# A change to a kernel

A Trainium2 kernel in Tile. Each change is traced through the code before it is run; then its result is given, and at the end why.

## The inputs

From the reference program:

~~~python
D_MODEL = 1024
BATCH = 1
SEQ = 256
DEPTH = 1
CHUNK = 64
CONV_K = 4
GDN_HEADS = D_MODEL // 128
GDN_DK = 128
GDN_DV = 128
GDN_QK = GDN_HEADS * GDN_DK
GDN_V = GDN_HEADS * GDN_DV
GDN_CONV_CH = 2 * GDN_QK + GDN_V
SSD_P = 64
SSD_HEADS = D_MODEL // SSD_P
SSD_G = 2
SSD_N = 128
SSD_INNER = SSD_HEADS * SSD_P
SSD_BC = SSD_G * SSD_N
SSD_CONV_CH = SSD_INNER + 2 * SSD_BC
MIX_WIDTH = GDN_V + SSD_INNER
IN_WIDTH = GDN_CONV_CH + GDN_V + 2 * GDN_HEADS + SSD_INNER + SSD_CONV_CH + SSD_HEADS
N_EXPERTS = 32
TOP_K = 4
D_FF = D_MODEL
SWIGLU_ALPHA = 1.702
SWIGLU_LIMIT = 7.0
EXPERT_BLOCK = 128
EPS = 1e-6
kernel_name = "hybrid_gdn_ssd_moe_adaln_block"
_first_inputs = setup_inputs
_narrow_inputs = setup_inputs
~~~

The reference program's inputs, by name, type and shape:

~~~text
x: float32 [1, 256, 1024]
c: float32 [1, 1024]
ada_w: float32 [1, 1024, 6144]
ada_b: float32 [1, 6144]
norm1_g: float32 [1, 1024]
norm2_g: float32 [1, 1024]
w_in: float32 [1, 1024, 6688]
gdn_conv_w: float32 [1, 4, 3072]
gdn_a_log: float32 [1, 8]
gdn_dt_bias: float32 [1, 8]
gdn_norm_g: float32 [1, 128]
ssd_conv_w: float32 [1, 4, 1536]
ssd_conv_b: float32 [1, 1536]
ssd_a_log: float32 [1, 16]
ssd_dt_bias: float32 [1, 16]
ssd_d: float32 [1, 16]
ssd_norm_g: float32 [1, 1024]
w_out: float32 [1, 2048, 1024]
router_w: float32 [1, 1024, 32]
router_b: float32 [1, 32]
moe_w_gu: float32 [1, 32, 1024, 2048]
moe_b_gu: float32 [1, 32, 2048]
moe_w_down: float32 [1, 32, 1024, 1024]
moe_b_down: float32 [1, 32, 1024]
final_g: float32 [1024]
~~~

## The kernel

This version passes the check below. Parts that the changes do not touch are left out, as marked.

~~~python
from contextlib import ExitStack, nullcontext
import concourse.bass as bass
import concourse.tile as tile
from concourse import mybir
from concourse._compat import with_exitstack
import concourse._compat as _compat
def _warn_once_fixed(msg, *args, **kwargs):
    pass
_compat.warn_once_per_call_stack = _warn_once_fixed
_compat.log.warn_once_per_call_stack = _warn_once_fixed
try:
    import concourse.bass as _b
    _b.log.warn_once_per_call_stack = _warn_once_fixed
except Exception:
    pass
FT = mybir.dt.float32
I32 = mybir.dt.int32
BF = mybir.dt.bfloat16
FR = mybir.dt.float32r
AF = mybir.ActivationFunctionType
OP = mybir.AluOpType
PSUM = bass.MemoryType.PSUM
AX = mybir.AxisListType
D = 1024
KT = D // 128
SEQ = 256
NH = 8
NS = 16
NE = 32
EPS = 1e-6
CAP = 64
XCAP = 32
XMAX = (SEQ - CAP) // XCAP
RING = 8
SLOTS = ("w5", "w6", "w7", "w0", "w1", "g", "odd", "c", "hT", "s2", "s1", "even", "xd", "s3", "w2", "w3", "w4", "yh",
         "yl", "xT")
@with_exitstack
def trunk_kernel(ctx: ExitStack, tc: tile.TileContext, x, c, ada_w, ada_b, norm1_g, norm2_g, w_in,
                 gdn_conv_w, gdn_a_log, gdn_dt_bias, gdn_norm_g, ssd_conv_w, ssd_conv_b, ssd_a_log,
                 ssd_dt_bias, ssd_d, ssd_norm_g, w_out, router_w, router_b, moe_w_gu, moe_b_gu,
                 moe_w_down, moe_b_down, final_g, out, dbg=None, n_static=NE):
    nc = tc.nc
    V, S, T, G = nc.vector, nc.scalar, nc.tensor, nc.gpsimd
    dbg = dbg or {}
    def dump(name, ap):
        if name in dbg:
            nc.gpsimd.dma_start(dbg[name], ap)
    const = ctx.enter_context(tc.tile_pool(name="const", bufs=1))
    ring = ctx.enter_context(tc.tile_pool(name="ring", bufs=1, reuse_waits="tile"))
    front = ExitStack()
    gd = front.enter_context(tc.tile_pool(name="gdn", bufs=1))
    fr = front.enter_context(tc.tile_pool(name="front", bufs=1))
    fc = front.enter_context(tc.tile_pool(name="frontc", bufs=1))
    ps = front.enter_context(tc.tile_pool(name="psum", bufs=1, space=PSUM))
    ps2 = front.enter_context(tc.tile_pool(name="psum2", bufs=1, space=PSUM))
    def slot(tag, name, dt=FT, size=2048):
        return ring.tile([128, size], dt, name=name, tag=tag, bufs=1)
    last_load = [None]
    def load(src, shape, tag, chain=False, steps=1):
        w = slot(tag, "w")
        n = 1
        for s in shape:
            n *= s
        v = w[:, :n]
        if len(shape) == 2:
            v = v.rearrange("p (a b) -> p a b", a=shape[0])
        with tc.issue_after(last_load[0].ins) if chain and last_load[0] else nullcontext():
            for i in range(steps):
                c = slice(i * v.shape[1] // steps, (i + 1) * v.shape[1] // steps)
                last_load[0] = nc.sync.dma_start(v[:, c], src[:, c])
        return v
    gu_src = moe_w_gu.rearrange("o e (k p) n -> p (o e) k n", p=128)
    dn_src = moe_w_down.rearrange("o e (p k) n -> p (o e) k n", p=128)
    seq = [(e, i) for e in range(n_static) for i in range(12)]
    W = {}
    def fetch(n):
        while len(W) < min(n, len(seq)):
            e, i = seq[len(W)]
            src = gu_src[:, e, i] if i < 8 else dn_src[:, e, 2 * i - 16:2 * i - 14]
            W[e, i] = load(src, [2 * D] if i < 8 else [2, D], SLOTS[len(W) % len(SLOTS)], True,
                           2 if len(W) == len(seq) - 1 else 1)
    def pmm():
        return ps2.tile([128, 512], FT, name="mm", tag="mm", bufs=2)
    def pg():
        return ps.tile([128, 512], FT, name="g", tag="g", bufs=4)
    def piv():
        return ps2.tile([128, 2, 512], FT, name="iv", tag="iv", bufs=1)
    def ts(t):
        return slice(t * 128, t * 128 + 128)
    crows = fc.tile([8, 128], FT)
    nc.sync.dma_start(crows, c.rearrange("o (a p) -> (o a) p", p=128))
    ROW = {}
    def load_rows(tile_, col0, queue, what):
        r = 0
        for name, ap, n in what:
            queue.dma_start(tile_[r:r + n], ap.rearrange("o (a p) -> (o a) p", p=128))
            ROW[name] = col0 + r
            r += n
    rows = fc.tile([56, 128], FT)
    load_rows(rows, 0, nc.sync, (("n1", norm1_g, 8), ("ab", ada_b, 48)))
    xt = const.tile([128, 2, D], FT)
    nc.scalar.dma_start(xt, x.rearrange("b (t p) d -> p (b t) d", p=128))
# ... lines 103 to 107 left out
    def part(tag, off, shape):
        if tag not in parts:
            parts[tag] = slot(tag, "t_" + tag)
        n = 1
        for d in shape:
            n *= d
        v = parts[tag][:, off:off + n]
        names = "abcd"[:len(shape)]
        return v if len(shape) == 1 else v.rearrange("p (" + " ".join(names) + ") -> p " + " ".join(names),
                                                     **{k: d for k, d in zip(names[1:], shape[1:])})
    BC = part("s3", 0, [4, SEQ])
    nth = {}
    def turn(name, n=2):
        nth[name] = (nth.get(name, -1) + 1) % n
        return nth[name]
    taken = [0]
    def tmp(n, dt=FT):
        taken[0] += n
        v = scratch[:, taken[0] - n:taken[0]]
        return v if dt is FT else v.bitcast(dt)
    ji = tmp(128, I32)
    G.iota(ji, pattern=[[1, 128]], base=0, channel_multiplier=-1)
    pcol_i = tmp(64, I32)
    G.iota(pcol_i, pattern=[[0, 64]], base=0, channel_multiplier=1)
    l64 = tmp(64, I32)
    G.iota(l64, pattern=[[1, 64]], base=0, channel_multiplier=0)
    rows2 = fc.tile([48, 128], FT)
    load_rows(rows2, 64, nc.gpsimd, (("n2", norm2_g, 8), ("scb", ssd_conv_b, 12), ("sng", ssd_norm_g, 8),
                                     ("gng", gdn_norm_g, 1)))
    wbd = fc.tile([128, KT, 32], FT)
    nc.gpsimd.dma_start(wbd[:, :, 0:16], w_in[:, :, 4096:4112].rearrange("o (k p) n -> p (o k) n", p=128))
    nc.gpsimd.dma_start(wbd[:, :, 16:32], w_in[:, :, 6672:6688].rearrange("o (k p) n -> p (o k) n", p=128))
    prow = fc.tile([1, 96], FT)
    r0 = 0
    PR = {}
# ... lines 143 to 151 left out
    rw = fc.tile([128, KT, NE], FT)
    nc.gpsimd.dma_start(rw, router_w.rearrange("o (k p) e -> p (o k) e", p=128))
    g1b = fc.tile([128, D], FT)
    g2p = {cap: const.tile([128, D * cap // 128], FT, name=f"g2p{cap}") for cap in (CAP, XCAP)}
    ident = const.tile([128, 128], FT)
    V.tensor_scalar(ident, ji, 0.0, None, op0=OP.is_equal)
    incl = fc.tile([128, 128], FT)
    V.tensor_scalar(incl, ji, 0.0, None, op0=OP.is_ge)
    after_r = fc.tile([128, 128], FR, name="after")
    V.tensor_scalar(after_r, ji, 0.0, None, op0=OP.is_lt)
    after = after_r.bitcast(FT)
    before = fc.tile([128, 128], FT)
    V.tensor_scalar(before, ji, 0.0, None, op0=OP.is_gt)
    ones_r = fc.tile([128, 128], FR, name="ones")
    V.tensor_scalar(ones_r, ji, 0.0, 1.0, op0=OP.mult, op1=OP.add)
    ones = ones_r.bitcast(FT)
    half_r = fc.tile([128, 2, 128], FR, name="half")
# ... lines 169 to 173 left out
    colc = fc.tile([128, 4], FT)
# ... lines 175 to 178 left out
    quarter = fc.tile([128, 128], FT)
    V.memset(quarter, 0.0)
    for j in range(4):
        V.memset(quarter[32 * j:32 * j + 1], 1.0)
    s64 = tmp(64, I32)
    V.tensor_scalar(s64, pcol_i, 63, None, op0=OP.bitwise_and)
    x64 = tmp(64, I32)
    V.tensor_tensor(x64, l64, s64, op=OP.bitwise_xor)
    l64f = const.tile([128, 64], FT)
    V.tensor_copy(l64f, l64)
    s64f = tmp(64)
    V.tensor_copy(s64f, s64)
    x64f = tmp(64)
    V.tensor_copy(x64f, x64)
    incl64 = fc.tile([128, 64], FT)
    V.tensor_tensor(incl64, l64f, s64f, op=OP.is_ge)
    id64 = fc.tile([128, 64], FT)
    V.tensor_tensor(id64, l64f, s64f, op=OP.is_equal)
    lt64 = tmp(64)
    V.tensor_tensor(lt64, l64f, s64f, op=OP.is_lt)
    after_br = fc.tile([128, 128], FR, name="afterb")
    V.tensor_scalar(after_br, ones, 0.0, None, op0=OP.mult)
    after_b = after_br.bitcast(FT)
    V.tensor_copy(after_br[0:64, 0:64], after[0:64, 0:64])
    V.tensor_copy(after_br[64:128, 64:128], after[64:128, 64:128])
    mls = {}
    lvl = tmp(64)
    for b in (1, 2, 4, 8, 16, 32):
        V.tensor_scalar(lvl, x64f, float(b), None, op0=OP.is_ge)
        m = fc.tile([128, 64], FT, name=f"mls{b}")
        V.scalar_tensor_tensor(m, x64f, float(2 * b), lvl, op0=OP.is_lt, op1=OP.mult)
        mls[b] = m
        if b == 1:
            m1sl = fc.tile([128, 64], FT)
            V.tensor_tensor(m1sl, m, incl64, op=OP.mult)
        V.tensor_tensor(m, m, lt64, op=OP.mult)
    def rsqrt(v, shape, pool, name):
        y = pool.tile(shape, FT, name=name + "y")
        t = pool.tile(shape, FT, name=name + "t")
        yi = y.bitcast(I32)
        V.tensor_scalar(yi, v.bitcast(I32), 1, None, op0=OP.logical_shift_right)
        V.tensor_scalar(yi, yi, -1.0, float(0x5F3759DF), op0=OP.mult, op1=OP.add)
        for it in range(3):
            V.tensor_tensor(t, y, y, op=OP.mult)
            V.scalar_tensor_tensor(t, t, -0.5, v, op0=OP.mult, op1=OP.mult)
            V.scalar_tensor_tensor(y, t, 1.5, y, op0=OP.add, op1=OP.mult)
        return y
    cact = fc.tile([128, KT], FT)
    cth = fc.tile([128, KT], FT)
# ... lines 228 to 231 left out
    V.tensor_scalar(cact, cact, 0.5, None, op0=OP.mult)
    cols = fc.tile([128, 128], FT)
    def to_cols(r, n, c0):
        p = pg()
        T.transpose(p[:, :n], r[:n], ident[:n, :n])
        V.tensor_copy(cols[:, c0:c0 + n], p[:, :n])
    to_cols(rows, 56, 0)
    def col(name, n):
        return cols[:, ROW[name]:ROW[name] + n]
    A1 = fc.tile([128, KT], FT)
    sh1 = fc.tile([128, KT], FT)
    A2 = const.tile([128, KT], FT)
    sh2 = const.tile([128, KT], FT)
    def run_all(gen):
        for _ in gen:
            pass
    units, issued, done, oacc, free = [], [0], [0], [], set()
    class Job:
        def __init__(self, unit, i):
            self.unit, self.i = unit, i
        def mm(self, part):
            self.unit.mm(self, part)
            if part and self.i:
                self.unit.release()
        def post(self):
            self.unit.post(self)
    class Win:
        def __init__(self, c0, *use):
            self.c0, self.use = c0, use
            self.jobs = [Job(self, i) for i in range(2)]
        def load(self):
            self.w = load(win_src[:, :, self.c0:self.c0 + 256], [KT, 256], self.tag, self in loads[:10])
        def release(self):
            self.w = None
            issue(self.tag)
        def mm(self, job, part):
            if part == 0:
                job.p = pmm()[:, :SEQ]
            self.mm_k(job, range(part * KT // 2, (part + 1) * KT // 2))
        def mm_k(self, job, ks):
            for k in ks:
                T.matmul(job.p, self.w[:, k, ts(job.i)], hT[:, k], start=(k == 0), stop=(k == KT - 1))
        def post(self, job):
            self.use[job.i](job.p)
    class Ada:
        def __init__(self, c0, finish):
            self.c0, self.finish = c0, finish
            self.jobs = []
        def load(self):
            self.w = load(ada_src[:, :, self.c0:self.c0 + 256], [KT, 256], self.tag, self in loads[:10])
# ... lines 282 to 305 left out
    def ada_cols(u, dst):
        p = pg()
        for i in range(2):
            last = T.matmul(p[:, i:i + 1], u.a[:, ts(i)], u.over[:, 0:1], start=True, stop=True)
        V.tensor_tensor(dst, p[:, 0:2], col("ab", 48)[:, u.c0 // 128:u.c0 // 128 + 2], op=OP.add)
        return last
    def ada_rows(u, dst):
        p = pg()
        for i in range(2):
            T.matmul(p[:, :256], ones_r, u.parts[:, i], start=(i == 0), stop=(i == 1))
        for d, r in dst:
            V.tensor_tensor(d, d, p[r, :256], op=OP.add)
    class Wout:
        def __init__(self, nn, kp):
            self.nn, self.kp = nn, kp
            self.jobs = [Job(self, i) for i in range(2)]
        def load(self):
            self.w = load(wout_src[:, 4 * self.kp:4 * self.kp + 4, self.nn * 512:self.nn * 512 + 512], [4, 512], self.tag, True)
        def release(self):
            self.w = None
            issue(self.tag)
        def mm(self, job, t):
            k0 = 4 * self.kp + 2 * job.i
            if k0 == 0 and t == 0:
                if self.nn:
                    oacc.append([pmm(), pmm()])
                else:
                    p2 = piv()
                    oacc.append([p2[:, 0], p2[:, 1]])
            for i in range(2):
                k = k0 + i
                T.matmul(oacc[self.nn][t], ys[self.kp][:, k % 4, ts(t)], self.w[:, 2 * job.i + i], start=(k == 0),
                         stop=(k == 15))
        def post(self, job):
            if self.kp == 3 and job.i == 1:
                residual(self.nn)
    class Early:
        def __init__(self, tag):
            self.tag = tag
        def load(self):
            fetch(len(W) + 1)
    def issue(tag):
        free.add(tag)
        while issued[0] < len(loads) and loads[issued[0]].tag in free:
            u = loads[issued[0]]
            free.remove(u.tag)
            issued[0] += 1
            u.load()
# ... lines 354 to 357 left out
        def between():
            if sums:
                try:
                    next(sums[0][0])
                except StopIteration:
                    late.append([1, sums.pop(0)[1]])
# ... lines 364 to 386 left out
    def finish_ada(kind, c0, dst):
        u = Ada(c0, None)
        u.rows = kind is ada_rows
        u.finish = lambda: kind(u, dst)
        return u
# ... lines 392 to 404 left out
    def conv(p, wc, bias, dst):
        acc = part("c", 1024 + turn("cacc") * SEQ, [SEQ])
        S.activation(acc, p, AF.Identity, bias=(0.0 if bias is None else bias), scale=wc(3))
        for s in (1, 2, 3):
            V.scalar_tensor_tensor(acc[:, s:], p[:, :SEQ - s], wc(3 - s), acc[:, s:], op0=OP.mult, op1=OP.add)
        th = part("c", 512 + turn("cth") * SEQ, [SEQ])
        S.activation(th, acc, AF.Tanh)
        if len(dst.shape) == 3:
            th, acc = (v.rearrange("p (c l) -> p c l", l=64) for v in (th, acc))
        V.scalar_tensor_tensor(dst, th, 1.0, acc, op0=OP.add, op1=OP.mult)
    def gate2(p, dst):
        th = part("c", 512 + turn("cth") * SEQ, [SEQ])
        S.activation(th, p, AF.Tanh, scale=0.5)
        if len(dst.shape) == 3:
            th, p = (v.rearrange("p (c l) -> p c l", l=64) for v in (th, p))
        V.scalar_tensor_tensor(dst, th, 1.0, p, op0=OP.add, op1=OP.mult)
    held = {}
    def hold(key, make):
        if key not in held:
            held[key] = make()
        return held[key]
    def pair_tile(pr, name):
        return part(("even", "odd")[pr % 2], ("kT", "qT", "vT", "zp").index(name) * 512, [4, 2, 64])
    def gdn_win(pr, kind):
        base = {"kT": 1024, "qT": 0, "vT": 2048, "zp": 3072}[kind]
        def use(hp):
            ct = (base + 256 * pr) // 128 + hp
            def f(p):
                dst = pair_tile(pr, kind)[:, :, hp]
                if kind == "zp":
                    gate2(p, dst)
                else:
                    conv(p, lambda j: cwg[:, j * 24 + ct:j * 24 + ct + 1], None, dst)
            return f
        return Win(base + 256 * pr, use(0), use(1))
    def ssd_win(c0, dst):
        def use(i):
            ct = (c0 - 5136) // 128 + i
            return lambda p: conv(p, lambda j: cws[:, j * 12 + ct:j * 12 + ct + 1], cbs[:, ct:ct + 1], dst(i))
        return Win(c0, use(0), use(1))
    def gate_tile(qd):
        return part("even", (3, 2, 0, 1)[qd] * 512, [2, SEQ])
    def ssd_gate(qd):
        def use(i):
            return lambda p: gate2(p, gate_tile(qd)[:, i])
        return Win(4112 + 256 * qd, use(0), use(1))
    def xT_(i):
        return hold("xT", lambda: slot("xT", "xT").rearrange("p (i m) -> p i m", i=8))[:, i]
# ... lines 453 to 475 left out
    ss1 = fc.tile([128, 2], FT)
# ... lines 477 to 510 left out
    cwg = fc.tile([128, 96], FT)
# ... lines 512 to 514 left out
    cws = fc.tile([128, 48], FT)
# ... lines 516 to 518 left out
    cbs = fc.tile([128, 12], FT)
    V.tensor_scalar(cbs, col("scb", 12), 0.5, None, op0=OP.mult)
    gng = fc.tile([128, 1], FT)
    V.tensor_scalar(gng, col("gng", 1), 0.5, None, op0=OP.mult)
    sng = fc.tile([128, 8], FT)
    V.tensor_scalar(sng, col("sng", 8), 0.5, None, op0=OP.mult)
    pb = fc.tile([128, 96], FT)
    p = pg()
    T.matmul(p[:, :96], ones[0:1, :], prow, start=True, stop=True)
    V.tensor_copy(pb, p[:, :96])
    def halves(dst, src):
        sv = src.rearrange("p (i h) -> p i h", h=2)
        V.tensor_copy(dst[0:64], sv[0:64, :, 0])
        V.tensor_copy(dst[64:128], sv[64:128, :, 1])
    alh = fc.tile([128, 4], FT)
    halves(alh, pb[:, PR["al"]])
    dbh = fc.tile([128, 4], FT)
    halves(dbh, pb[:, PR["db"]])
    dcol = fc.tile([128, 8], FT)
    halves(dcol, pb[:, PR["sd"]])
    nal = fc.tile([128, 4], FT)
    S.activation(nal, alh, AF.Exp)
    V.tensor_scalar(nal, nal, -1.0, None, op0=OP.mult)
    nals = fc.tile([128, 16], FT)
# ... lines 543 to 548 left out
    bd = fr.tile([32, 4, 2, 64], FT, name="bd", tag="rot", bufs=3)
# ... lines 550 to 554 left out
    sp = fc.tile([128, 48], FT)
    beta = fc.tile([128, 4, 4], FT)
# ... lines 557 to 566 left out
    S.activation(beta, beta, AF.Exp, scale=-1.0)
    V.tensor_scalar(beta, beta, 1.0, None, op0=OP.add)
    V.reciprocal(beta, beta)
    ab_ = fc.tile([128, 48], FT)
    V.scalar_tensor_tensor(ab_, sp, -1.0, sp, op0=OP.mult, op1=OP.max)
    ee = fc.tile([128, 48], FT)
    S.activation(ee, ab_, AF.Exp, scale=-1.0)
    s1 = fc.tile([128, 48], FT)
    V.tensor_scalar(s1, ee, 2.0, None, op0=OP.add)
    V.reciprocal(s1, s1)
    V.tensor_tensor(s1, s1, ee, op=OP.mult)
    s2 = fc.tile([128, 48], FT)
    V.tensor_tensor(s2, s1, s1, op=OP.mult)
    pl = fc.tile([128, 48], FT)
# ... lines 581 to 583 left out
    V.scalar_tensor_tensor(pl, pl, 2.0, s1, op0=OP.add, op1=OP.mult)
    V.scalar_tensor_tensor(sp, sp, 0.0, pl, op0=OP.max, op1=OP.add)
    gg = fc.tile([128, 4, 4], FT)
# ... lines 587 to 589 left out
    sa = fc.tile([128, 2, 16], FT)
    V.tensor_tensor(sa, dtt, nals[:, None, :].to_broadcast([128, 2, 16]), op=OP.mult)
    gg2 = fc.tile([128, 2, 4, 4], FR)
    sa2 = fc.tile([128, 2, 2, 16], FR)
    for v2, v in ((gg2, gg), (sa2, sa)):
        V.tensor_copy(v2[:, 0], v)
        ins = V.tensor_tensor(v2[:, 1], v, v2[:, 0], op=OP.subtract)
# ... lines 597 to 600 left out
    kd = fc.tile([128, 4, 4], FT)
    cd = fc.tile([128, 2, 4, 4], FT)
    dec0 = fc.tile([128, 16], FT)
# ... lines 604 to 619 left out
    def bc64(m):
        return m[:, None, :].to_broadcast([128, 4, 64])
    def c4(v):
        return v.rearrange("p (c l) -> p c l", c=4)
    def gdn_pair(pr):
# ... lines 625 to 631 left out
        S.activation(qsq, qT, AF.Square, scale=128 * EPS ** 0.5)
# ... lines 633 to 639 left out
        DT = part("g", 512, [4, 64])
        S.activation(DT, c4(pd[:, :256]), AF.Exp)
        V.tensor_tensor(DT, DT, bc64(incl64), op=OP.mult)
        kk = gd.tile([128, 4], FT, name="kk", bufs=2)
        V.tensor_scalar(kk, pd[:, 256:260], EPS, None, op0=OP.add)
        rk = rsqrt(kk, [128, 4], gd, "rk")
        rinv = gd.tile([128, 4], FT, name="rinv", bufs=2)
        V.tensor_tensor(rinv, kk, rk, op=OP.mult)
        aa = gd.tile([128, 4], FT, name="aa", bufs=2)
        V.tensor_tensor(aa, rk, rk, op=OP.mult)
# ... lines 650 to 652 left out
        def scores(p, r):
            for ch in range(4):
                for hp in range(2):
                    T.matmul(p[hp * 64:hp * 64 + 64, ch * 64:ch * 64 + 64], kT[:, ch, hp], r[:, ch, hp],
                             start=True, stop=True)
# ... lines 658 to 660 left out
        N = part("s3", 1024, [4, 64])
        V.tensor_tensor(N, c4(p[:, 0:256]), aD, op=OP.mult)
        N1 = part("g", 1024, [4, 64])
        V.tensor_tensor(N1, N, bc64(m1sl), op=OP.mult)
        Q = Qb[pr % 2]
        eg = fr.tile([128, 4, 2, 64], FT, name="eg", tag="rot", bufs=3)
# ... lines 667 to 698 left out
        def each(f):
            for i in range(2):
                for bank, hp in ((0, 0), (1, 1), (0, 1), (1, 0)):
                    f(bank, 2 * bank + i, slice(hp * 64, hp * 64 + 64), i)
        XZ = part("s2", 0, [2, 2, 2, 64])
# ... lines 704 to 711 left out
        for b in (2, 4, 8, 16, 32):
            Y = part("g", 1024, [4, 64])
# ... lines 714 to 739 left out
        for ch in range(4):
            if ch:
# ... lines 742 to 744 left out
                R = part("g", 1664 + ch % 2 * 128, [128])
                V.tensor_tensor(R, Vr[:, ch], p[:, :128], op=OP.subtract)
                yield
            else:
                R = Vr[:, 0]
# ... lines 750 to 774 left out
        osq = fr.tile([128, 4, 128], FT, name="osq", tag="rot", bufs=3)
# ... lines 776 to 781 left out
        vv = gd.tile([128, 4], FT, name="vv", bufs=2)
# ... lines 783 to 795 left out
    def run(gen, upto, steps):
        left = 2 * (upto - done[0])
        owed = 0.0
        for _ in gen:
            owed += left / steps
            while owed >= 1:
                next(filler, None)
                owed -= 1
        while done[0] < upto:
            next(filler)
        next(filler, None)
    bias3 = const.tile([96, 3 * D], BF)
    bf = tmp(D)[:96]
    chores = []
    def gate_chore(dst, c0):
        chores.append(lambda: nc.sync.dma_start(dst, ada_b[:, c0:c0 + dst.shape[1]].to_broadcast(list(dst.shape))))
    def bias_load(i, src):
        chores.append(lambda: nc.sync.dma_start(bf[32 * i:32 * i + 32], src))
    def bias_part(j):
        def f():
            bp = fr.tile([96, D], BF, name=f"bias{j}", tag="rot", bufs=3)
            V.tensor_copy(bp, bf)
            if j < 2:
                V.tensor_tensor(bf, bf, bp, op=OP.subtract)
            for i in range(3):
                nc.scalar.dma_start(bias3[32 * j:32 * j + 32, i * D:i * D + D], bp[32 * i:32 * i + 32])
        chores.append(f)
    for i, src in enumerate((moe_b_gu[0, :, 0:D], moe_b_gu[0, :, D:2 * D], moe_b_down[0])):
# ... lines 824 to 839 left out
    def ssd():
# ... lines 841 to 845 left out
        CB = part("s1", 0, [4, 128])
# ... lines 847 to 852 left out
        xd = part("xd", 0, [2, 16, 64])
# ... lines 854 to 864 left out
        for g in range(2):
            hs_ = slice(8 * g, 8 * g + 8)
            xe = fr.tile([128, 8, 64], FT, name="xe", tag="rot", bufs=3)
# ... lines 868 to 873 left out
        def make_ra(qd, t):
            r = [fr.tile([128, 512], FR, name="ra", tag="rot", bufs=3) for i in range(2)]
            for i, E in enumerate((V, G)):
                E.tensor_tensor(c4(r[i]), incl[:, None, :].to_broadcast([128, 4, 128]),
                                sa2[:, i, t, 4 * qd:4 * qd + 4][:, :, None].to_broadcast([128, 4, 128]), op=OP.mult)
            return r
        ras = make_ra(0, 0)
        yield
        for qd in range(4):
# ... lines 883 to 924 left out
            if qd % 2:
# ... lines 926 to 928 left out
                for t in range(2):
                    T.matmul(pn[:, 2 * g + t:2 * g + t + 1], ysum[:, ts(t)], colc[:, 3:4], start=True, stop=True)
                s4 = gd.tile([128, 2], FT, name="s4")
                V.tensor_scalar(s4, pn[:, 2 * g:2 * g + 2], 0.25, EPS, op0=OP.mult, op1=OP.add)
# ... lines 933 to 935 left out
                for t in range(2):
                    T.transpose(p[:, ts(t)], rsd[:, t:t + 1].to_broadcast([128, 128]), ident)
                for ct in range(4 * g, 4 * g + 4):
                    V.scalar_tensor_tensor(ys[2 + g][:, ct % 4], xT[:, ct], sng[:, ct:ct + 1], p[:, 0:256],
# ... lines 940 to 949 left out
    rwA = fc.tile([128, KT, NE], FT)
    V.tensor_tensor(rwA, rw, A2[:, :, None].to_broadcast([128, KT, NE]), op=OP.mult)
    p = pg()
    for k in range(KT):
        T.matmul(p[:NE, 0:1], rw[:, k], sh2[:, k:k + 1], start=(k == 0), stop=(k == KT - 1))
    ccol = fc.tile([NE, 1], FT)
    V.tensor_copy(ccol, p[:NE, 0:1])
    crow = fc.tile([128, NE], FT)
    def router_row():
        p = pg()
        T.transpose(p[:, :NE], ccol.to_broadcast([NE, 128]), ident[:NE, :NE])
        V.tensor_tensor(crow, p[:, :NE], pb[:, PR["rb"]], op=OP.add)
    dump("g1b", g1b)
    dump("A2", A2)
    id3 = const.tile([96, NE], BF)
    for j in range(3):
        V.tensor_copy(id3[32 * j:32 * j + 32], ident[0:NE, 0:NE])
    slots = {}
    for cap in (CAP, XCAP):
        slots[cap] = const.tile([128, 128], FT, name=f"slots{cap}")
        for i in range(128 // cap):
            V.tensor_scalar(slots[cap][:, i * cap:i * cap + cap], l64f[:, :cap], 1.0, None, op0=OP.add)
    odd = const.tile([128, 2], FT, name="odd")
    for i in range(4):
        V.memset(odd[32 * i:32 * i + 32, i % 2:i % 2 + 1], 1.0)
        V.memset(odd[32 * i:32 * i + 32, 1 - i % 2:2 - i % 2], 0.0)
    ss2 = fc.tile([128, 2, 4], FT)
    late = {}
    def residual(n):
        ns = slice(n * 512, (n + 1) * 512)
        if not late:
            late["x1T"] = slot("xT", "x1T").rearrange("p (k m) -> p k m", k=KT)
            late["plg"] = pg()
        x1T, plg = late["x1T"], late["plg"]
        for t in range(2):
            o = fr.tile([128, 512], FT, name="otmp", tag="rot", bufs=3)
# ... lines 986 to 992 left out
            for i in range(4):
                T.transpose(p[:, ts(i)], xt[:, t, n * 512 + i * 128:n * 512 + (i + 1) * 128], ident)
            S.activation(x1T[:, 4 * n:4 * n + 4, ts(t)], c4(p), AF.Copy)
            for k in range(4 * n, 4 * n + 4):
                late["last"] = T.matmul(plg[:, n * 64 + t * 32:n * 64 + t * 32 + 32], x1T[:, k, ts(t)], rwA[:, k],
                                        start=(k == 4 * n), stop=(k == 4 * n + 3))
    run(ssd(), 62, 26)
    fetch(len(W) + 4)
    for _ in filler:
# ... lines 1002 to 1004 left out
    s2s = fc.tile([128, 2], FT)
    V.tensor_reduce(s2s, ss2, op=OP.add, axis=AX.X)
    V.tensor_scalar(s2s, s2s, 1.0 / D, EPS, op0=OP.mult, op1=OP.add)
    rs2 = rsqrt(s2s, [128, 2], const, "n2s")
    def rt(name, n=NE, pool=fc):
        return pool.tile([128, 2, n], FT, name=name)
# ... lines 1011 to 1015 left out
    m8 = fc.tile([128, 2, 8], FT)
    for t in range(2):
        V.max(m8[:, t], lg[:, t])
    thr = m8[:, :, 3:4].to_broadcast([128, 2, NE])
    gt = rt("gt", pool=const)
    V.tensor_tensor(gt, lg, m8[:, :, 0:1].to_broadcast([128, 2, NE]), op=OP.subtract)
    S.activation(gt, gt, AF.Exp)
    sel = rt("sel")
    V.tensor_tensor(sel, lg, thr, op=OP.is_gt)
    ngt = fc.tile([128, 2], FT)
    V.tensor_reduce(ngt, sel, op=OP.add, axis=AX.X)
    eqs = rt("eqs")
    V.tensor_tensor(eqs, lg, thr, op=OP.is_equal)
    eq = rt("eq")
    V.tensor_copy(eq, eqs)
    V.tensor_tensor(eq[:, :, 0:1], eq[:, :, 0:1], ngt[:, :, None], op=OP.add)
    cum = rt("cum")
    for t in range(2):
        V.tensor_tensor_scan(cum[:, t], ones[:, :NE], eq[:, t], 0.0, op0=OP.mult, op1=OP.add)
    V.scalar_tensor_tensor(eqs, cum, 4.0, eqs, op0=OP.is_le, op1=OP.mult)
    V.tensor_tensor(sel, sel, eqs, op=OP.add)
    p = pg()
    for t in range(2):
        T.matmul(p[0:32, 64:96], ones[:, 0:32], sel[:, t], start=(t == 0), stop=(t == 1))
    T.matmul(p[:, 0:32], before, sel[:, 0], start=True, stop=True)
    T.matmul(p[:, 32:64], before, sel[:, 1], start=True, stop=False)
    posm = T.matmul(p[:, 32:64], ones, sel[:, 0], start=False, stop=True)
    nmax = fc.tile([1, 1], FT)
    V.tensor_reduce(nmax, p[0:1, 64:96], op=OP.max, axis=AX.X)
    nblk = fc.tile([1, NE + 1], I32)
    V.tensor_scalar(nblk[:, :NE], p[0:1, 64:96], float(CAP), float(XCAP - 1 - CAP), op0=OP.max, op1=OP.add)
    V.tensor_scalar(nblk[:, NE:], nmax, float(CAP), float(XCAP - 1 - CAP), op0=OP.max, op1=OP.add)
    xblk = const.tile([1, NE + 2], I32)
    V.tensor_scalar(xblk[:, :NE + 1], nblk, XCAP.bit_length() - 1, None, op0=OP.arith_shift_right)
    V.tensor_scalar(xblk[:, NE + 1:], xblk[:, NE:NE + 1], 1.0, None, op0=OP.subtract)
    V.tensor_tensor(xblk[:, NE + 1:], xblk[:, NE + 1:], xblk[:, NE - 1:NE], op=OP.max)
    pos = rt("pos", pool=const)
    V.scalar_tensor_tensor(pos, p[:, :64].rearrange("p (t e) -> p t e", t=2), 1.0, sel, op0=OP.add, op1=OP.mult)
    V.tensor_tensor(gt, gt, sel, op=OP.mult)
    den = fc.tile([128, 2], FT)
    V.tensor_reduce(den, gt, op=OP.add, axis=AX.X)
    V.reciprocal(den, den)
    V.tensor_tensor(gt, gt, den[:, :, None].to_broadcast([128, 2, NE]), op=OP.mult)
    dump("lg", lg)
    dump("gt", gt)
    dump("pos", pos)
    front.close()
    mk = ctx.enter_context(tc.tile_pool(name="moe", bufs=2, reuse_waits="tile"))
    pm = ctx.enter_context(tc.tile_pool(name="pmoe", bufs=1, space=PSUM, reuse_waits="tile"))
    pa = ctx.enter_context(tc.tile_pool(name="pacc", bufs=1, space=PSUM, reuse_waits="tile"))
    pacc = [pa.tile([128, 2, 512], FT, name=f"acc{t}") for t in range(2)]
    def pw(tag="pw"):
        return pm.tile([128, 512], FT, name=tag, tag=tag)
    class Block:
        def __init__(self, weights, pick, cap=CAP):
            self.w, self.id, self.cap = weights, pick, cap
            self.parts = 128 // cap
            self.wid = D // self.parts
            self.nt = self.wid // 128
        def rows(self, j):
            return slice(j * self.cap, (j + 1) * self.cap)
        def cols(self, j):
            return slice(j * self.wid, (j + 1) * self.wid)
        def pick(self, pcol, gcol):
            self.P = mk.tile([128, 2, CAP], FT, name="P")[:, :, :self.cap]
            self.PG = mk.tile([128, 2, 128], FT, name="PG")
            sl = slots[self.cap]
            for t in range(2):
                V.tensor_scalar(self.P[:, t], sl[:, :self.cap], pcol(t), rs2[:, t:t + 1], op0=OP.is_equal, op1=OP.mult)
            for t in range(2):
                V.tensor_scalar(self.PG[:, t], sl, pcol(t), gcol(t), op0=OP.is_equal, op1=OP.mult)
        def gather(self):
            p = pw()
            for t in range(2):
                for h in range(self.parts):
                    T.matmul(p[self.rows(h), :self.wid], self.P[:, t], xt[:, t, self.cols(h)],
                             start=(t == 0), stop=(t == 1))
            self.xg = mk.tile([128, 512], FT, name="xg", tag="ye", bufs=1)[:, :self.wid]
            S.activation(self.xg, p[:, :self.wid], AF.Copy)
        def features(self):
            p = pw()
            nt, cap = self.nt, self.cap
            for i in range(nt):
                T.transpose(p[:, ts(i)], self.xg[:, ts(i)], ident)
            self.xe = xe = mk.tile([128, KT, cap], FT, name=f"xe{cap}", bufs=1)
            for k in range(KT):
                c0 = k % nt * 128 + k // nt * cap
                V.tensor_scalar(xe[:, k], p[:, c0:c0 + cap], A2[:, k:k + 1], sh2[:, k:k + 1], op0=OP.mult, op1=OP.add)
            p = pw("pU")
            for t in range(2):
                T.transpose(p[:, ts(t)], self.PG[:, t], ident)
            pt = p[:, :256].rearrange("p (t m) -> p t m", t=2)
            if self.parts == 2:
                QT = mk.tile([128, 2, 128], FR, name="QT", bufs=3)
                V.tensor_scalar(QT, pt, 0.0, None, op0=OP.is_gt)
                self.QT = [QT, QT]
            else:
                self.QT = [mk.tile([128, 2, 128], FR, name=f"QT{i}", bufs=1) for i in range(2)]
                for i in range(2):
                    V.tensor_scalar(self.QT[i], pt, 0.0, odd[:, i:i + 1], op0=OP.is_gt, op1=OP.mult)
            self.gs = mk.tile([128, 1], FT, name=f"gs{cap}", bufs=2 if cap == CAP else 1)
            V.tensor_reduce(self.gs, p[:, :256], op=OP.add, axis=AX.X)
# ... lines 1118 to 1122 left out
            def hid(v, o, j):
                return v[:, o:o + D].rearrange("p (q a r) -> p a q r", a=self.parts, r=self.nt)[:, j]
# ... lines 1125 to 1131 left out
        def swiglu(self):
            self.ga = ga = mk.tile([128, 512], FT, name="ga", bufs=1)[:, :self.wid]
            V.tensor_scalar(ga, self.pG, 7.0, None, op0=OP.min)
            th = mk.tile([128, 512], FT, name="th", bufs=1)[:, :self.wid]
            S.activation(th, ga, AF.Tanh, scale=0.851)
            up = mk.tile([128, 512], FT, name="up", bufs=1)[:, :self.wid]
            V.tensor_scalar(up, self.pU, 7.0, -7.0, op0=OP.min, op1=OP.max)
            V.scalar_tensor_tensor(ga, th, 1.0, ga, op0=OP.add, op1=OP.mult)
            V.scalar_tensor_tensor(ga, up, 1.0, ga, op0=OP.add, op1=OP.mult)
        def hidden(self):
            p = pw("pG")
            for i in range(self.nt):
                T.transpose(p[:, ts(i)], self.ga.rearrange("p (q r) -> p r q", r=self.nt)[:, i], ident)
            self.hT = mk.tile([128, 4, 128], FT, name="hTe", bufs=1)[:, :self.nt]
            S.activation(self.hT, p[:, :self.wid].rearrange("p (i m) -> p i m", i=self.nt), AF.Copy, scale=0.5)
        def down(self):
            wid = self.wid
            self.pY = pY = pw("pY" if self.cap == CAP else "pw")[:, :wid]
            idcol = self.id.to_broadcast([96, self.cap])
            for n in range(self.parts):
                T.matmul(pY[self.rows(n)], idcol, bias3[:, 2 * D + n * wid:2 * D + (n + 1) * wid],
                         start=True, stop=False)
            for k in range(KT):
                for n in range(self.parts):
                    T.matmul(pY[self.rows(n)], self.hT[:, k % self.nt, self.rows(k // self.nt)],
                             self.w(8 + k // 2)[:, k % 2, self.cols(n)], start=False, stop=(k == KT - 1))
        def result(self, steps=1):
            wid = self.wid
            ye = mk.tile([128, 512], FT, name="ye", tag="ye", bufs=1)[:, :wid]
            self.yh = mk.tile([128, 512], FR, name="yh", bufs=1)[:, :wid]
            self.yl = mk.tile([128, 512], FR, name="yl", bufs=1)[:, :wid]
            for i in range(steps):
                c = slice(i * wid // steps, (i + 1) * wid // steps)
                V.scalar_tensor_tensor(ye[:, c], self.pY[:, c], self.gs, g2p[self.cap][:, c], op0=OP.mult, op1=OP.mult)
                S.activation(self.yh[:, c], ye[:, c], AF.Copy)
                V.tensor_tensor(self.yl[:, c], ye[:, c], self.yh[:, c], op=OP.subtract)
        def scatter(self, steps=1):
            w = self.wid // steps
            for t in range(2):
                for i in range(steps):
                    for n in range(self.parts):
                        c = n * self.wid
                        half_ = slice(c // 512 * 64, c // 512 * 64 + 64)
                        dst = pacc[t][:, c // 512, c % 512 + i * w:c % 512 + (i + 1) * w]
                        for part in (self.yh, self.yl):
                            T.matmul(dst, self.QT[n % 2][half_, t], part[half_, i * w:(i + 1) * w], start=False,
                                     stop=part is self.yl, skip_group_check=True)
    GROUP = 4
    def extra_blocks(e):
        n = min(e + GROUP, NE)
        return nc.values_load_multi_w_load_instructions(xblk[0:1, e:n + 2 * (n == NE)], min_val=0, max_val=XMAX)
    fetch(len(SLOTS))
    for (n, t), after in zip(((0, 0), (0, 1), (1, 0), (1, 1)), (late["last"], late["last"], posm, posm)):
        with tc.issue_after(after.ins):
            T.matmul(pacc[t][:, n], ident, xt[:, t, n * 512:n * 512 + 512], start=True, stop=True)
    def block(e):
        return Block(lambda i: W[e, i], id3[:, e:e + 1])
    def extra_block(weights, pick, pcol, gcol):
        blk = Block(weights, pick, XCAP)
        blk.pick(pcol, gcol)
        blk.gather()
        blk.features()
        blk.gate_up()
        blk.swiglu()
        blk.hidden()
        blk.down()
        blk.result()
        blk.scatter()
    def extra(e):
        pc = mk.tile([128, 2, 1], FT, name="pc")
        V.tensor_scalar(pc, pos[:, :, e:e + 1], float(CAP), None, op0=OP.subtract)
        extra_block(lambda i: W[e, i], id3[:, e:e + 1], lambda t: pc[:, t], lambda t: gt[:, t, e:e + 1])
    def rest():
        tags = [t for t in SLOTS if t not in {SLOTS[n % len(SLOTS)] for n in range(len(seq) - 12, len(seq))}]
        with tc.For_i(0, NE) as e:
            nx = nc.values_load(xblk[0:1, bass.ds(e, 1)], min_val=0, max_val=XMAX)
            pc = mk.tile([128, 2, 1], FT, name="pc")
            V.tensor_copy(pc, pos[:, :, bass.ds(e, 1)])
            V.tensor_scalar(pc, pc, float(CAP), None, op0=OP.subtract)
            gc = mk.tile([128, 2, 1], FT, name="gc", bufs=1)
            V.tensor_copy(gc, gt[:, :, bass.ds(e, 1)])
            ic = mk.tile([96, 1], BF, name="ic", bufs=1)
            V.tensor_copy(ic, id3[:, bass.ds(e, 1)])
            with tc.For_i(1, nx):
                V.tensor_scalar(pc, pc, float(XCAP), None, op0=OP.subtract)
                ws = {}
                def weights(i):
                    if i not in ws:
                        if i < 8:
                            ws[i] = load(gu_src[:, bass.ds(e, 1), i].rearrange("p o n -> p (o n)"), [2 * D], tags[i])
                        else:
                            ws[i] = load(dn_src[:, bass.ds(e, 1), 2 * i - 16:2 * i - 14]
                                         .rearrange("p o k n -> p (o k) n"), [2, D], tags[i - 8])
                    return ws[i]
                extra_block(weights, ic, lambda t: pc[:, t], lambda t: gc[:, t])
    with tc.issue_after(late["last"].ins):
        tc.mark_branch_hint_location("more0", engines=[nc.tensor.engine])
    cur = block(0)
    cur.pick(lambda t: pos[:, t, 0:1], lambda t: gt[:, t, 0:1])
    cur.gather()
    cur.features()
    prev = None
    for e in range(n_static):
        fetch(12 * e + len(SLOTS))
        nxt = block(e + 1) if e + 1 < n_static else None
        if nxt:
            nxt.pick(lambda t: pos[:, t, e + 1:e + 2], lambda t: gt[:, t, e + 1:e + 2])
        if e % GROUP == 0:
            nxs = extra_blocks(e)[1]
        with tc.If(nxs[e % GROUP if nxt else -1] > 0, label=f"more{e}", preferred_fallthrough_block=True):
            if nxt:
                extra(e)
            else:
                with tc.If(nxs[e % GROUP] > 0):
                    extra(e)
                with tc.If(nxs[-2] > 1):
                    rest()
        if not nxt:
            fgb = slot(SLOTS[4], "fgb")[:, :D]
            nc.sync.dma_start(fgb, final_g.rearrange("(o d) -> o d", o=1).to_broadcast([128, D]))
        if prev:
            prev.result()
        cur.gate_up()
        cur.swiglu()
        if nxt:
            with tc.issue_after(cur.last.ins):
                tc.mark_branch_hint_location(f"more{e + 1}", engines=[nc.tensor.engine])
        if prev:
            with tc.issue_after(cur.last.ins):
                prev.scatter()
        if nxt:
            with tc.issue_after(cur.last.ins):
                nxt.gather()
        cur.hidden()
        if nxt:
            nxt.features()
        cur.down()
        prev = cur
        cur = nxt
    if prev:
        prev.result(2)
        prev.scatter(2)
    o2 = out.rearrange("b (t p) d -> p (b t) d", p=128)
    junk = slot(SLOTS[5], "junk")[:, :D]
    acc = [pacc[t].rearrange("p n d -> p (n d)") for t in range(2)]
    rf = []
    for t in range(2):
        ss = mk.tile([128, 1], FT, name=f"fss{t}", bufs=1)
        S.activation(junk, acc[t], AF.Square, accum_out=ss)
        V.tensor_scalar(ss, ss, 1.0 / D, EPS, op0=OP.mult, op1=OP.add)
        rf.append(rsqrt(ss, [128, 1], mk, f"rf{t}"))
    for t in range(2):
        o = slot(SLOTS[6 + t], "o")[:, :D]
        for n in range(2):
            ns = slice(n * 512, n * 512 + 512)
            V.scalar_tensor_tensor(o[:, ns], acc[t][:, ns], rf[t], fgb[:, ns], op0=OP.mult, op1=OP.mult)
            nc.sync.dma_start(o2[:, t, ns], o[:, ns])
_INS = ['x', 'c', 'ada_w', 'ada_b', 'norm1_g', 'norm2_g', 'w_in', 'gdn_conv_w', 'gdn_a_log', 'gdn_dt_bias',
        'gdn_norm_g', 'ssd_conv_w', 'ssd_conv_b', 'ssd_a_log', 'ssd_dt_bias', 'ssd_d', 'ssd_norm_g', 'w_out',
        'router_w', 'router_b', 'moe_w_gu', 'moe_b_gu', 'moe_w_down', 'moe_b_down', 'final_g']
_OUTS = [((1, 256, 1024), 'float32')]
def kernel(**inputs):
# ... lines 1294 to 1298 left out
    for name in _INS:
        a = _np.ascontiguousarray(inputs[name])
        arrays[f"in_{name}_dram"] = a
        args.append(nc.dram_tensor(f"in_{name}_dram", a.shape, mybir.dt.from_np(a.dtype), kind="ExternalInput").ap())
    for i, (shape, dtype) in enumerate(_OUTS):
        dt = mybir.dt.from_np(_np.dtype(dtype))
        args.append(nc.dram_tensor(f"out_{i}_dram", shape, dt, kind="ExternalOutput").ap())
# ... lines 1306 to 1310 left out
~~~

## The check

Each version is built for the chip and then run in the instruction-level simulator with its race detector on. The run must end, and the outputs must be finite and agree with the reference within bounds. A version can fail by a data race, a semaphore race, a deadlock, NaN or inf, wrong values, a read of memory that it has not written, or a refusal by the build. The simulator fills memory that was never written with NaN and refuses most reads of bytes that still belong to an earlier tile. Tile gives a tile its slot at its first write; tiles of one tag take their slots in the order in which the code first writes them, while other ready work may be reordered; a deadlock over slots is found when the kernel is built. The race detector takes semaphore waits and drains, with what follows from them, as order. Queue order serves between TensorE's matmuls and transposes, except in the row-tile case below; on another engine it does not order a compute instruction's write after an earlier compute instruction's read, whatever the distance. It also counts as data races, when nothing orders them, two engines on one PSUM bank and 32-partition quadrant, reads included; two matmuls from different row tiles of one tiling mode into one bank and quadrant; and two Pool instructions in which different Q7 cores both read or both write the same 16 partitions, the cores being counted from each operand's start partition. A wait on an engine's compute instruction covers its earlier compute instructions. Most reads of SBUF or PSUM bytes last written under another tensor's name are refused, padding included.

## Change 1, to the kernel above

~~~diff
--- before.py
+++ after.py
@@ -32,6 +32,8 @@
 XCAP = 32
 XMAX = (SEQ - CAP) // XCAP
 RING = 8
+FIRST = 4
+BUSY = 12
 SLOTS = ("w5", "w6", "w7", "w0", "w1", "g", "odd", "c", "hT", "s2", "s1", "even", "xd", "s3", "w2", "w3", "w4", "yh",
          "yl", "xT")
 @with_exitstack
@@ -72,11 +74,21 @@
     gu_src = moe_w_gu.rearrange("o e (k p) n -> p (o e) k n", p=128)
     dn_src = moe_w_down.rearrange("o e (p k) n -> p (o e) k n", p=128)
     seq = [(e, i) for e in range(n_static) for i in range(12)]
-    W = {}
+    W, which, turns = {}, {}, []
     def fetch(n):
         while len(W) < min(n, len(seq)):
             e, i = seq[len(W)]
-            src = gu_src[:, e, i] if i < 8 else dn_src[:, e, 2 * i - 16:2 * i - 14]
+            if e < FIRST:
+                src = gu_src[:, e, i] if i < 8 else dn_src[:, e, 2 * i - 16:2 * i - 14]
+            else:
+                if e not in which:
+                    with tc.issue_after(last_load[0].ins):
+                        _, vs = nc.values_load_multi_w_load_instructions(
+                            turns[0][0:1, e:e + 4], engines=[nc.sync.engine], min_val=0, max_val=NE - 1)
+                    which.update({e + j: v for j, v in enumerate(vs)})
+                ds = bass.ds(which[e], 1)
+                src = (gu_src[:, ds, i].rearrange("p o n -> p (o n)") if i < 8 else
+                       dn_src[:, ds, 2 * i - 16:2 * i - 14].rearrange("p o k n -> p (o k) n"))
             W[e, i] = load(src, [2 * D] if i < 8 else [2, D], SLOTS[len(W) % len(SLOTS)], True,
                            2 if len(W) == len(seq) - 1 else 1)
     def pmm():
@@ -186,6 +198,8 @@
     V.tensor_tensor(x64, l64, s64, op=OP.bitwise_xor)
     l64f = const.tile([128, 64], FT)
     V.tensor_copy(l64f, l64)
+    ecol = const.tile([32, 1], FT, name="ecol")
+    V.tensor_copy(ecol, pcol_i[0:32, 0:1])
     s64f = tmp(64)
     V.tensor_copy(s64f, s64)
     x64f = tmp(64)
@@ -961,6 +975,10 @@
         V.tensor_tensor(crow, p[:, :NE], pb[:, PR["rb"]], op=OP.add)
     dump("g1b", g1b)
     dump("A2", A2)
+    cnts = const.tile([32, NE], FT, name="cnts")
+    eye32 = const.tile([32, 2, NE], FT, name="eye32")
+    V.tensor_copy(eye32[:, 0], ident[0:32, 0:32])
+    V.tensor_copy(eye32[:, 1], after[0:32, 0:32])
     id3 = const.tile([96, NE], BF)
     for j in range(3):
         V.tensor_copy(id3[32 * j:32 * j + 32], ident[0:NE, 0:NE])
@@ -1040,15 +1058,14 @@
     T.matmul(p[:, 0:32], before, sel[:, 0], start=True, stop=True)
     T.matmul(p[:, 32:64], before, sel[:, 1], start=True, stop=False)
     posm = T.matmul(p[:, 32:64], ones, sel[:, 0], start=False, stop=True)
+    S.activation(cnts, p[0:32, 64:96], AF.Copy)
     nmax = fc.tile([1, 1], FT)
     V.tensor_reduce(nmax, p[0:1, 64:96], op=OP.max, axis=AX.X)
     nblk = fc.tile([1, NE + 1], I32)
     V.tensor_scalar(nblk[:, :NE], p[0:1, 64:96], float(CAP), float(XCAP - 1 - CAP), op0=OP.max, op1=OP.add)
     V.tensor_scalar(nblk[:, NE:], nmax, float(CAP), float(XCAP - 1 - CAP), op0=OP.max, op1=OP.add)
-    xblk = const.tile([1, NE + 2], I32)
-    V.tensor_scalar(xblk[:, :NE + 1], nblk, XCAP.bit_length() - 1, None, op0=OP.arith_shift_right)
-    V.tensor_scalar(xblk[:, NE + 1:], xblk[:, NE:NE + 1], 1.0, None, op0=OP.subtract)
-    V.tensor_tensor(xblk[:, NE + 1:], xblk[:, NE + 1:], xblk[:, NE - 1:NE], op=OP.max)
+    xblk = const.tile([1, NE + 1], I32)
+    V.tensor_scalar(xblk, nblk, XCAP.bit_length() - 1, None, op0=OP.arith_shift_right)
     pos = rt("pos", pool=const)
     V.scalar_tensor_tensor(pos, p[:, :64].rearrange("p (t e) -> p t e", t=2), 1.0, sel, op0=OP.add, op1=OP.mult)
     V.tensor_tensor(gt, gt, sel, op=OP.mult)
@@ -1179,13 +1196,71 @@
     GROUP = 4
     def extra_blocks(e):
         n = min(e + GROUP, NE)
-        return nc.values_load_multi_w_load_instructions(xblk[0:1, e:n + 2 * (n == NE)], min_val=0, max_val=XMAX)
+        return nc.values_load_multi_w_load_instructions((xblk if e < FIRST else small["xblk"])[0:1, e:n + 2 * (n == NE)], min_val=0, max_val=XMAX)
     fetch(len(SLOTS))
     for (n, t), after in zip(((0, 0), (0, 1), (1, 0), (1, 1)), (late["last"], late["last"], posm, posm)):
         with tc.issue_after(after.ins):
             T.matmul(pacc[t][:, n], ident, xt[:, t, n * 512:n * 512 + 512], start=True, stop=True)
     def block(e):
-        return Block(lambda i: W[e, i], id3[:, e:e + 1])
+        return Block(lambda i: W[e, i], ident_of(e))
+    def ident_of(e):
+        return (id3 if e < FIRST else id3P)[:, e:e + 1]
+    def place(e):
+        return (pos if e < FIRST else posP)[:, :, e:e + 1]
+    def share(e, t):
+        return (gt if e < FIRST else gtP)[:, t, e:e + 1]
+    small = {}
+    posP = mk.tile([128, 2, NE], FT, name="posP", bufs=1)
+    gtP = mk.tile([128, 2, NE], FT, name="gtP", bufs=1)
+    id3P = mk.tile([96, NE], BF, name="id3P", bufs=1)
+    def order_places():
+        p = pw()
+        for i, v in enumerate((pos, gt)):
+            for t in range(2):
+                T.transpose(p[0:32, (2 * i + t) * 128:(2 * i + t + 1) * 128], v[:, t], ident)
+        pgT = small["pgT"] = mk.tile([128, 512], FT, name="th", bufs=1)[0:32]
+        S.activation(pgT, p[0:32], AF.Copy)
+        x = mk.tile([32, 3, NE], FT, name="more", bufs=1)
+        r = mk.tile([32, 8], FT, name="places", bufs=1)
+        V.tensor_scalar(x[:, 0], cnts, float(CAP), None, op0=OP.is_gt)
+        V.memset(x[:, 0, 0:FIRST], 0.0)
+        V.tensor_reduce(r[:, 0:1], x[:, 0], op=OP.add, axis=AX.X)
+        for i in range(2):
+            V.tensor_tensor(x[:, 1 + i], x[:, 0], eye32[:, i], op=OP.mult)
+        V.tensor_reduce(r[:, 1:3], x[:, 1:3], op=OP.add, axis=AX.X)
+        V.tensor_tensor(x[:, 0], cnts, eye32[:, 0], op=OP.mult)
+        V.tensor_reduce(r[:, 7:8], x[:, 0], op=OP.add, axis=AX.X)
+        V.tensor_tensor(r[:, 3:4], ecol, r[:, 2:3], op=OP.subtract)
+        V.scalar_tensor_tensor(r[:, 4:5], r[:, 3:4], float(BUSY), r[:, 0:1], op0=OP.is_ge, op1=OP.mult)
+        V.tensor_tensor(r[:, 3:4], r[:, 3:4], r[:, 4:5], op=OP.add)
+        V.tensor_scalar(r[:, 5:6], r[:, 0:1], -1.0, float(NE), op0=OP.mult, op1=OP.add)
+        V.scalar_tensor_tensor(r[:, 5:6], r[:, 5:6], float(BUSY), r[:, 2:3], op0=OP.min, op1=OP.add)
+        V.tensor_tensor(r[:, 5:6], r[:, 5:6], r[:, 3:4], op=OP.subtract)
+        V.scalar_tensor_tensor(r[:, 3:4], r[:, 5:6], r[:, 1:2], r[:, 3:4], op0=OP.mult, op1=OP.add)
+        hot = mk.tile([32, NE], FT, name="hot", bufs=1)
+        V.tensor_scalar(hot, l64f[0:32, 0:NE], r[:, 3:4], None, op0=OP.is_equal)
+        for j in range(3):
+            V.tensor_copy(id3P[32 * j:32 * j + 32], hot)
+        small.update(hot=hot, r=r)
+    def order_apply():
+        hot, pgT, r = small["hot"], small["pgT"], small["r"]
+        p = pw()
+        for i in range(4):
+            T.matmul(p[:, i * 32:i * 32 + 32], pgT[:, ts(i)], hot, start=True, stop=True)
+        T.matmul(p[0:1, 128:160], ecol, hot, start=True, stop=True)
+        T.matmul(p[0:1, 160:192], r[:, 7:8], hot, start=True, stop=True)
+        S.activation(posP, p[:, 0:64].rearrange("p (t e) -> p t e", t=2), AF.Copy)
+        S.activation(gtP, p[:, 64:128].rearrange("p (t e) -> p t e", t=2), AF.Copy)
+        turn_ = mk.tile([1, NE], I32, name="turns", bufs=1)
+        V.tensor_scalar(turn_, p[0:1, 128:160], 0.0, None, op0=OP.add)
+        turns.append(turn_)
+        nb = mk.tile([1, NE], I32, name="nb", bufs=1)
+        V.tensor_scalar(nb, p[0:1, 160:192], float(CAP), float(XCAP - 1 - CAP), op0=OP.max, op1=OP.add)
+        xb = small["xblk"] = mk.tile([1, NE + 2], I32, name="xblkP", bufs=1)
+        V.tensor_scalar(xb[:, :NE], nb, XCAP.bit_length() - 1, None, op0=OP.arith_shift_right)
+        V.tensor_copy(xb[:, NE:NE + 1], xblk[:, NE:NE + 1])
+        V.tensor_scalar(xb[:, NE + 1:], xb[:, NE:NE + 1], 1.0, None, op0=OP.subtract)
+        V.tensor_tensor(xb[:, NE + 1:], xb[:, NE + 1:], xb[:, NE - 1:NE], op=OP.max)
     def extra_block(weights, pick, pcol, gcol):
         blk = Block(weights, pick, XCAP)
         blk.pick(pcol, gcol)
@@ -1199,8 +1274,8 @@
         blk.scatter()
     def extra(e):
         pc = mk.tile([128, 2, 1], FT, name="pc")
-        V.tensor_scalar(pc, pos[:, :, e:e + 1], float(CAP), None, op0=OP.subtract)
-        extra_block(lambda i: W[e, i], id3[:, e:e + 1], lambda t: pc[:, t], lambda t: gt[:, t, e:e + 1])
+        V.tensor_scalar(pc, place(e), float(CAP), None, op0=OP.subtract)
+        extra_block(lambda i: W[e, i], ident_of(e), lambda t: pc[:, t], lambda t: share(e, t))
     def rest():
         tags = [t for t in SLOTS if t not in {SLOTS[n % len(SLOTS)] for n in range(len(seq) - 12, len(seq))}]
         with tc.For_i(0, NE) as e:
@@ -1235,7 +1310,7 @@
         fetch(12 * e + len(SLOTS))
         nxt = block(e + 1) if e + 1 < n_static else None
         if nxt:
-            nxt.pick(lambda t: pos[:, t, e + 1:e + 2], lambda t: gt[:, t, e + 1:e + 2])
+            nxt.pick(lambda t: place(e + 1)[:, t], lambda t: share(e + 1, t))
         if e % GROUP == 0:
             nxs = extra_blocks(e)[1]
         with tc.If(nxs[e % GROUP if nxt else -1] > 0, label=f"more{e}", preferred_fallthrough_block=True):
@@ -1266,6 +1341,8 @@
         if nxt:
             nxt.features()
         cur.down()
+        if e < 2:
+            (order_places, order_apply)[e]()
         prev = cur
         cur = nxt
     if prev:
~~~

### Trace

1. The diff, in order.
 - Constants `FIRST = 4` and `BUSY = 12`.
 - `fetch`: from expert place 4 on, weight sources are indexed by SP registers loaded from `turns[0]`.
 - `ecol` [32,1] is taken from `pcol_i`; `eye32` [32,2,32] from `ident` and `after`; `cnts` [32,32] from the PSUM tile `p[0:32, 64:96]`.
 - `xblk` shrinks to NE+1 columns; the last-pair column moves to `xblkP`.
 - `extra_blocks`, `block`, `extra` and `pick` choose original or permuted `xblk`/`pos`/`gt`/`id3` by `e < FIRST`.
 - New `order_places` and `order_apply`: tiles `posP`, `gtP`, `id3P`, `more`, `places`, `hot`, `turns`, `nb`, `xblkP`, one tile named `th`, and PSUM tag `pw`.
 - The main loop calls `order_places` after `cur.down()` at e=0 and `order_apply` after `cur.down()` at e=1.

2. `fetch`: is `turns[0]` present when needed? `fetch(12 * e + len(SLOTS))` asks for 20 at e=0 (experts 0 and 1), 32 at e=1 (indices 24 to 31, expert 2), 44 at e=2 (expert 3), and 56 at e=3 (indices 48 to 55, expert 4). `turns.append(turn_)` is traced at the end of e=1, so the list is filled two trips earlier. Groups are 4..7, 8..11, up to 28..31, and `turns` has 32 columns. The four values per load match `e + j`.

3. `cnts`: the producing matmul uses `ones[:, 0:32]` as stationary operand, so every one of 32 output rows holds the counts of all experts. ScalarE reads that bank beside VectorE's `tensor_reduce`; Tile's bank tracker serializes two engines on one bank within a tensor. The 32x32 region is written in full. `p` is not reused before.

4. `eye32` and `ecol`: `ji` is column minus partition, so `after` is 1 where column < partition. `eye32[:, 1]` therefore sums the experts before a given one. `ecol` holds 0..31 as fp32 from an int32 iota. Both are fully written before use.

5. Place arithmetic, with busy experts 6 and 20, nb=2. `r0`=2; `r1` is 1 on partitions 6 and 20; `r2` is 0 up to 6, 1 for 7..20, 2 after. For partition 0: r3=0, r4=0, place 0. For partition 6: r3=6, r5=min(30,12)+0=12, place 6+(12-6)=12. For 20: r3=19, then 21; r5=13; place 13. For 13: r3=12, r4=2, place 14. For 31: r3=29, then 31. Distinct places 0..31. The memset of `x[:, 0, 0:FIRST]` keeps experts 0..3 at places 0..3. The arithmetic is a permutation.

6. `hot` has original expert on the partition and place on the column. `id3P[:, q]` is thus one-hot at the original expert in each 32-row group, which is how `bias3` is laid out. `posP` is `pgT.T @ hot`, column q taking the original expert's values; `turn_` is `ecol.T @ hot`. Matmuls write disjoint columns of one bank with `start=True` and never accumulate, so cleared bits do no harm under the Trainium skill's PSUM page. Operands sit at partition 0 on both sides; K=32.

7. Last group of `extra_blocks`: `small["xblk"][0:1, 28:34]` has width 34, so six values; `nxs[-1]` is column 33 and `nxs[-2]` is column 32. Column 33 is max(max blocks - 1, last place's blocks). For e=0 the slice is `xblk[0:1, 0:4]` of 33 columns. `rest` still indexes the original `xblk`, `pos`, `gt` and `id3` with original expert numbers. No index is out of range.

8. The tile named `th`. `order_places` has `pgT = small["pgT"] = mk.tile([128, 512], FT, name="th", bufs=1)[0:32]`. `swiglu` has `th = mk.tile([128, 512], FT, name="th", bufs=1)`. The kernel writes an explicit `tag="ye"` where two names must share, so a name without a tag acts as the tag; both tiles use the one slot of `th`. Who else claims it between the write and the last read of `pgT`?
 - End of e=0: `S.activation(pgT, p[0:32], AF.Copy)` takes the slot, after swiglu(0) has released it.
 - e=1, inside `tc.If(... label="more1")`: `extra(1)` calls `extra_block`, whose `blk.swiglu()` writes a new `th`.
 - e=1, after the If: `cur.swiglu()` writes another `th`.
 - End of e=1: `order_apply` reads `pgT[:, ts(i)]` in four matmuls. These are the last accessors, and the release of `pgT` depends on all of them.

9. Could the scheduler hoist the `order_apply` matmuls over the two later `th` writes, since other ready work may be reordered? For `cur.swiglu()` alone this looks possible: the matmuls need only `pgT`, `hot`, `ecol`, `r` and a `pw` slot, not `ga` or `hT`. So that claim alone is not a proof.

10. The If block removes the escape. The `order_apply` matmuls write `p = pw()`, tag `pw`, one buffer in pool `pmoe`. Tiles of one tag are first written in code order. `extra(1)` inside `more1` takes `pw` in `gather`, in `features`, and in `down`, where `pw("pY" if self.cap == CAP else "pw")` picks `pw` for cap 32. So `order_apply`'s `p` must follow extra(1)'s `down` tile. That `down` needs `hT`, which needs `ga`, which needs extra(1)'s `th`, which needs `pgT` released, which needs `order_apply`'s matmuls. The cycle is closed. The If body is also scheduled as one unit, so nothing from outside can be interleaved into it. It is traced whether or not the branch is taken at run time.

11. Remaining places, briefly. `hot`, `places`, `turns`, `nb`, `more`, `xblkP`, `posP`, `gtP` and `id3P` are each allocated once, with no second claimant. `order_places`' own `pw` tile is released by the copy into `pgT`, so it adds no cycle. GpSimd touches no PSUM here, and narrow PSUM writes do not occur. The lines left out of `gate_up` cannot lift the cycle, which runs through printed lines.

12. Weighing: arithmetic, indices and operand rules hold. The one fault is the `th` slot held from the end of e=0 to the end of e=1 across extra(1), with tag `pw` order blocking any hoist. It does not depend on data or schedule, and the slot search at build time meets it before any run. The forecast is a slot deadlock found while building.

Verdict before the run: it deadlocks (chance of passing: 5 in 100).

### Result

The version deadlocked.

~~~text
DeadlockException: Deadlock detected!
Tile pY_4067 (needed by I-4068, InstMatmult from kernel.py::1169) is waiting for a slot of tag 'pY' (without tag= or offset=, a tile's tag is its name) of pool 'pmoe' (bufs=1); all of that tag's slots are held by pY_3706.
Tile th_3901 (needed by I-3784, BassTileConditionalBlock from kernel.py::1316) is waiting for a slot of tag 'th' (without tag= or offset=, a tile's tag is its name) of pool 'moe' (bufs=1); all of that tag's slots are held by th_3730.
Tile w_4104 (needed by I-4105, InstDMACopy from kernel.py::72) is waiting for a slot of tag 'xd' of pool 'ring' (bufs=1); all of that tag's slots are held by w_3162.
If the tiles on a line above must be live at the same time, raise bufs= for their tag or give some of them another tag.
  line 1383, in kernel: with tile.TileContext(nc) as tc:
~~~

## Trying a fix

Steps 8 and 10 found it: `th_3730` is `pgT`, and `th_3901` is wanted by the `more1` block I-3784, whose `extra(1)` precedes `order_apply`'s reads. `pY_4067` and `w_4104`, waiting on `pY_3706` and `w_3162`, are work stuck behind it. A repair must read `pgT` before the next `th`.

~~~diff
--- before.py
+++ after.py
@@ -1342,6 +1342,7 @@
             nxt.features()
         cur.down()
-        if e < 2:
-            (order_places, order_apply)[e]()
+        if e == 1:
+            order_places()
+            order_apply()
         prev = cur
         cur = nxt
~~~

`pgT` now takes `th` after swiglu(1) and is read before `extra(2)`; the two `pw` tiles follow each other with no `th` claim between. `turns`, `posP`, `gtP` and `id3P` are now all traced at e=1, before their first use at e=3 or later. No tile is added, which matters because printed tiles leave roughly 1 KiB of SBUF and a separate `pgT` needs 2 KiB. Hidden risks are that narrow space total, register pressure, and the dynamic loads on SP. Chance of passing: 80 in 100.

The patched version passed the check.

The run confirms that the cycle is gone and that no second fault lay behind it in the check; the patched version was not run on a chip. The patch cures the fault. It gives up starting `order_places` one trip earlier, beside expert 1's work. "A repair must read `pgT` before the next `th`" is too strong: `pgT` under a tag of its own would also do if 2 KiB were free. The "roughly 1 KiB" left was not tested. "With no `th` claim between" leaves out `pgT`'s own claim, which stands between the two `pw` tiles; no other tile claims `th` there.

## Why change 1 failed

The rule that decides the case is the one stated under The check: tiles of one tag are first written in code order. With one buffer, a later tile also waits for the last use of the earlier one. The message shows only the wait for the slot; the `pw` order that keeps the readers back comes from the rule and the code. Before the change, `th` was written and last read within one `swiglu`, so no later claimant could stand between the two.

On a chip. The build stops while the instructions are being ordered, so no program exists and nothing reaches a chip.

The trace in hindsight. The forecast was right, and by the true cause. Steps 8 and 10 decide the case and hold: the one finds the slot held across `extra(1)`, the other shows why the readers cannot pass the block. The result does not test the case of step 9, `cur.swiglu()` alone, since the message has the `more1` block waiting for `th`.

The sums of step 5 recount correctly, and the patched version keeps that arithmetic. Step 11's remark on `gate_up` touches left-out lines, but the verdict does not rest on them.

To carry over. When a change borrows an existing one-buffer tag for a value, list every write of that tag between its write and last read, conditional blocks included, and check whether a data dependence or another tag's write order forces the last read behind one of them.
